# A change to a kernel

A Trainium2 kernel in raw Bass. Each change is traced through the code before it is run; then its result is given, and at the end why.

## The inputs

From the reference program:

~~~python
D_MODEL = 1024
BATCH = 1
SEQ = 256
DEPTH = 2
DEC_BATCH = 8
DEC_SEQ = 1
PAST_LEN = 2048
PAGE_SIZE = 128
MIX_DIM = 2 * D_MODEL
RWKV_DIM = MIX_DIM // 2
RWKV_HEAD = 64
RWKV_HEADS = RWKV_DIM // RWKV_HEAD
DECAY_LORA = 64
AAA_LORA = 64
GATE_LORA = 160
RWKV_PROJ = 3 * RWKV_DIM + DECAY_LORA + AAA_LORA + GATE_LORA
RWKV_GN_EPS = 64e-5
SC_DIM = MIX_DIM // 4
SC_WIDTH = 3
SC_PROJ = 3 * SC_DIM
SSM_DIM = MIX_DIM // 4
SSM_HEADDIM = 64
SSM_HEADS = SSM_DIM // SSM_HEADDIM
SSM_GROUPS = 2
SSM_STATE = 128
SSM_CONV = 4
SSM_CONV_DIM = SSM_DIM + 2 * SSM_GROUPS * SSM_STATE
SSM_PROJ = SSM_DIM + SSM_CONV_DIM + SSM_HEADS
SSD_CHUNK = 128
IN_COLS = RWKV_PROJ + SC_PROJ + SSM_PROJ
D_FF = 2816
NORM_EPS = 1e-6
kernel_name = 'hymba_rwkv7_shortconv_mamba2_macaron_step'
~~~

The reference program's inputs, by name, type and shape:

~~~text
x_prompt: float32 [1, 256, 1024]
x_sample: float32 [8, 1, 1024]
state_rwkv_shift: float32 [2, 8, 3360]
state_rwkv_wkv: float32 [2, 8, 16, 64, 64]
state_sc_buf: float32 [2, 8, 2, 512]
state_ssm_conv: float32 [2, 8, 3, 1024]
state_ssm: float32 [2, 8, 8, 64, 128]
norm_ffn1: float32 [2, 1024]
ffn1_w_in: float32 [2, 1024, 5632]
ffn1_w_out: float32 [2, 2816, 1024]
norm_mix: float32 [2, 1024]
w_in: float32 [2, 1024, 6440]
rwkv_mu: float32 [2, 3360]
rwkv_w0: float32 [2, 1024]
rwkv_w2: float32 [2, 64, 1024]
rwkv_a0: float32 [2, 1024]
rwkv_a2: float32 [2, 64, 1024]
rwkv_g2: float32 [2, 160, 1024]
rwkv_k_k: float32 [2, 1024]
rwkv_k_a: float32 [2, 1024]
rwkv_r_k: float32 [2, 16, 64]
rwkv_ln_w: float32 [2, 1024]
rwkv_ln_b: float32 [2, 1024]
sc_conv_w: float32 [2, 3, 512]
sc_norm: float32 [2, 512]
ssm_conv_w: float32 [2, 4, 1024]
ssm_conv_b: float32 [2, 1024]
ssm_dt_bias: float32 [2, 8]
ssm_A_log: float32 [2, 8]
ssm_D: float32 [2, 8]
ssm_norm: float32 [2, 512]
w_out: float32 [2, 2048, 1024]
norm_ffn2: float32 [2, 1024]
ffn2_w_in: float32 [2, 1024, 5632]
ffn2_w_out: float32 [2, 2816, 1024]
norm_final: float32 [1024]
~~~

## The kernel

This version passes the check below. Parts that the changes do not touch are left out, as marked.

~~~python
from contextlib import ExitStack
import numpy as np
import concourse.bass as bass
from concourse import mybir
F32 = mybir.dt.float32
F32R = mybir.dt.float32r
ALU = mybir.AluOpType
ACT = mybir.ActivationFunctionType
AX = mybir.AxisListType
P = 128
D = 1024
T = 256
# ... lines 13 to 19 left out
RT = 8
# ... lines 21 to 28 left out
C = 64
NCH = T // C
NORM_EPS = 1e-6
GN_EPS = 64e-5
DECAY = float(np.exp(-0.5))
LN_SCALE = 2.0 ** 20
LEVELS = (2, 4, 8, 16, 32)
ROWS_A = (("norm_ffn1", 8), ("norm_mix", 8), ("norm_ffn2", 8), ("rwkv_mu", 27), ("rwkv_w0", 8), ("rwkv_a0", 8),
          ("rwkv_k_k", 8), ("rwkv_k_a", 8), ("rwkv_r_k", 8), ("rwkv_ln_w", 8), ("rwkv_ln_b", 8))
ROWS_B = (("sc_conv_w", 12), ("sc_norm", 4), ("ssm_conv_w", 32), ("ssm_conv_b", 8), ("ssm_norm", 4))
COL = {}
for _rows, _base in ((ROWS_A, 0), (ROWS_B, P)):
    _at = _base
    for _name, _n in _rows:
        COL[_name] = _at
        _at += _n
NCOLS = P + sum(n for _, n in ROWS_B)
def shape_constants():
    i = np.arange(P)
    same = (i[:, None] // C) == (i[None, :] // C)
    parts = {}
    parts["ident"] = np.eye(P)
# ... lines 51 to 61 stand in the diff
    one = np.zeros((P, 8, P))
    pair = np.zeros((P, 4, P))
    for h in range(8):
        one[h, h] = 1.0
        pair[h, h // 2, (h % 2) * HS:(h % 2 + 1) * HS] = 1.0
    parts["row8"] = one.reshape(P, -1)
    parts["pair8"] = pair.reshape(P, -1)
    parts["scan"] = np.tile((np.arange(C + 1) > 0) * 1.0, NCH)[None, :].repeat(P, 0)
    at, where = 0, {}
    for name, a in parts.items():
        where[name] = (at, a.shape[1])
        at += a.shape[1]
    return np.concatenate(list(parts.values()), 1).astype(np.float32), where
CONST_WHERE = shape_constants()[1]
class Stage:
    def __init__(self, nc, tag):
        self.nc, self.tag, self.ctx, self.sems, self.named = nc, tag, ExitStack(), [], {}
    def __enter__(self):
        return self
    def sem(self, name):
        s = self.ctx.enter_context(self.nc.semaphore(f"{self.tag}_{name}"))
        self.sems.append(s)
        return s
    def s(self, name):
        if name not in self.named:
            self.named[name] = self.sem(name)
        return self.named[name]
    def sb(self, name, shape, dt=F32):
        return self.ctx.enter_context(self.nc.sbuf_tensor(f"{self.tag}_{name}", shape, dt))
# ... lines 91 to 98 left out
class Stream:
# ... lines 100 to 127 left out
    def split_hi(self, act, n):
# ... lines 129 to 134 left out
        act.activation(self.hi[:, n % self.RING, 0:k, 0:w], self._raw(n), ACT.Copy).then_inc(self.hi_ready, 1)
# ... lines 136 to 152 left out
class Env:
    def const(self, name):
        at, n = CONST_WHERE[name]
        return self.cst[:, at:at + n]
    def col(self, name, i=0, n=1):
        return self.cols[:, COL[name] + i:COL[name] + i + n]
def normed_input(st, env, gain, bank):
# ... lines 160 to 170 left out
    def pe_mean(pe):
        pe.wait_ge(squared, 1)
        for k in range(KT):
            mm = pe.matmul(env.ps[:, bank, 0:N], env.const("mean"), sq[:, k], start=k == 0, stop=k == KT - 1)
        mm.then_inc(summed, 1)
    def act_root(act):
        act.wait_ge(summed, 1)
        act.activation(rt[:], env.ps[:, bank, 0:N], ACT.Sqrt, bias=env.eps[:, 0:1]).then_inc(rooted, 1)
# ... lines 179 to 185 left out
    def act_hi(act):
        for k in range(KT):
            act.wait_ge(scaled, k + 1)
            act.activation(h_hi[:, k], sq[:, k], ACT.Copy).then_inc(hi_done, 1)
# ... lines 190 to 197 left out
def ffn_stage(nc, env, layer, tag, gain, w_in, w_out):
    with Stage(nc, tag) as st:
# ... lines 200 to 223 left out
        with nc.Block() as block:
# ... lines 225 to 233 left out
            def _(act):
# ... lines 235 to 244 left out
                def hidden_hi(m):
                    act.wait_ge(hid_done, m + 1)
                    act.activation(g_hi[:, m], hid[:, m % 2], ACT.Copy).then_inc(ghi_done, 1)
# ... lines 248 to 307 left out
def load_stage(nc, env, d):
    with Stage(nc, "load") as st:
# ... lines 310 to 313 left out
        with nc.Block() as block:
# ... lines 315 to 324 left out
            def _(pe):
                pe.wait_ge(cst_in, 16)
                pe.wait_ge(rows_in, 32)
                for k in range(KT):
                    for a in range(2):
                        pe.transpose(env.ps[:, k, a * P:(a + 1) * P], xp[:, a, k * P:(k + 1) * P], env.const("ident"))
                    pe.transpose(env.ps[:, k, T:N], xs[:, k * P:(k + 1) * P],
                                 env.const("ident")[0:NS, 0:NS]).then_inc(turned, 1)
# ... lines 333 to 337 left out
def vector_stage(nc, env, layer, d):
    with Stage(nc, "vec") as st:
# ... lines 340 to 347 left out
        for which, group in ((0, ROWS_A), (1, ROWS_B)):
            for name, n in group:
                src = d[name][layer]
                at = COL[name] - which * P
# ... lines 352 to 354 left out
                loads.append((rows[at:at + full, which, :], src[0:full * P].rearrange("(r f) -> r f", f=P)))
                if full < n:
                    loads.append((rows[at + full:at + n, which, 0:RWKV_PROJ - full * P],
# ... lines 358 to 363 left out
        ps = env.ps
        nb = sum(n for _, n in ROWS_B)
        with nc.Block() as block:
# ... lines 367 to 383 left out
            def _(pe):
                ident = env.const("ident")
                pe.wait_ge(landed, 16 * len(loads))
                pe.transpose(ps[:, 0, 0:P], rows[:, 0, :], ident)
                pe.transpose(ps[:, 0, P:P + nb], rows[0:nb, 1, :], ident[0:nb, 0:nb])
                for m in range(XT):
                    pe.transpose(ps[:, 1, m * NS:(m + 1) * NS], shift[:, m * P:(m + 1) * P], ident[0:NS, 0:NS])
                for m in range(ST):
                    pe.transpose(ps[:, 2, m * 16:(m + 1) * 16], scb[:, m * P:(m + 1) * P], ident[0:16, 0:16])
                for m in range(8):
                    pe.transpose(ps[:, 3, m * 24:(m + 1) * 24], conv[:, m * P:(m + 1) * P], ident[0:24, 0:24])
                for m in range(4):
                    mm = pe.matmul(ps[:, 4, m:m + 1], env.const("pair8")[0:8, m * P:(m + 1) * P], env.heads[:, 2:3],
# ... lines 397 to 411 left out
def final_stage(nc, env, d):
    with Stage(nc, "fin") as st:
# ... lines 414 to 419 left out
        ps = env.ps
        with nc.Block() as block:
# ... lines 422 to 434 left out
            def _(pe):
                ident = env.const("ident")
                pe.wait_ge(gain_in, 16)
                pe.transpose(ps[:, 7, 0:KT], rows[:], ident[0:KT, 0:KT]).then_inc(gain_turned, 1)
                pe.wait_ge(squared, 1)
                for k in range(KT):
                    mm = pe.matmul(ps[:, 6, 0:N], env.const("mean"), sq[:, k], start=k == 0, stop=k == KT - 1)
                mm.then_inc(summed, 1)
                for k in range(KT):
# ... lines 444 to 447 left out
                    for a in range(2):
                        pe.transpose(ps[:, b + a, 0:P], sq[:, k, a * P:(a + 1) * P], ident)
                    pe.transpose(ps[0:NS, b + 2, 0:P], sq[:, k, T:N], ident).then_inc(turned, 1)
# ... lines 451 to 465 left out
def projection_stage(nc, env, mix, layer, d):
    with Stage(nc, "proj") as st:
        w = d["w_in"][layer].rearrange("(k p) c -> p k c", p=P)
        pieces, halves, tiles = [], [], []
# ... lines 470 to 491 left out
        ps = env.ps
        with nc.Block() as block:
# ... lines 494 to 506 left out
            def _(act):
# ... lines 508 to 513 left out
                for n, (kind, m) in enumerate(tiles):
                    ws.split_hi(act, n + 4)
                    act.wait_ge(ws.used, n + 1)
                    bank, r = ps[:, n % 4, 0:N], halves[n][2]
                    if kind == "rwkv":
# ... lines 519 to 521 left out
                        act.activation(prev[0:r, m % 2, 1:1 + N], bank[0:r], ACT.Copy).then_inc(prev_in, 1)
                        act.activation(mix.xs[0:r, m], bank[0:r], ACT.Copy,
                                       scale=env.omu[0:r, m:m + 1]).then_inc(act_read, 1)
                    else:
                        dst = {"dt": lambda: mix.dt[:], "sc": lambda: mix.sc[:, m], "z": lambda: mix.z[:, m - 12],
                               "xbc": lambda: mix.xbc[:, m - 16, 3:3 + N]}[kind]()
                        act.activation(dst, bank[0:r], ACT.Copy).then_inc(act_read, 1)
            @block.vector
            def _(dve):
# ... lines 531 to 546 left out
                mu = env.col("rwkv_mu", 0, XT).unsqueeze(2).to_broadcast([P, XT, NS])
# ... lines 548 to 575 left out
def short_mixers_stage(nc, env, mix, layer, d):
    with Stage(nc, "ssm") as st:
        s, ps = st.s, env.ps
        ident, ones, mean = env.const("ident"), env.const("ones"), env.const("mean")
        neg, row8, pair8 = env.const("neg"), env.const("row8"), env.const("pair8")
# ... lines 581 to 588 left out
        tok = st.sb("tok_cum_dt", [P, 4, 8])
# ... lines 590 to 604 left out
        with nc.Block() as block:
# ... lines 606 to 627 left out
            def _(pool):
# ... lines 629 to 632 left out
                for m in range(4):
                    dec = spread[:, m, 0:NS].unsqueeze(2).to_broadcast([P, NS, P])
                    pool.tensor_tensor(hst[:, m], hst[:, m], dec, ALU.mult).then_inc(s("hst_decayed"), 1)
            @block.scalar
            def _(act):
# ... lines 638 to 653 left out
                act.activation(hfin[:], ps[:, 3, :].rearrange("p (m n) -> p m n", m=4), ACT.Copy).then_inc(s("hfin_done"), 1)
# ... lines 655 to 658 left out
                for i in range(ST):
                    act.wait_ge(s("sc_scaled"), i + 1)
                    act.activation(mix.ys_hi[:, i], acc[:, i], ACT.Copy).then_inc(s("sc_hi"), 1)
# ... lines 662 to 669 left out
                for m in range(4):
                    act.wait_ge(s("ssm_scaled"), m + 1)
                    act.activation(mix.ys_hi[:, ST + m], ym[:, m], ACT.Copy).then_inc(s("ssm_hi"), 1)
            @block.vector
            def _(dve):
# ... lines 675 to 693 left out
                dve.tensor_copy(tok[:], ps[:, 4, 0:32].rearrange("p (a h) -> p a h", a=4)).then_inc(s("tok_in"), 1)
                dve.wait_ge(s("tok_in"), 1)
                dve.wait_ge(s("xtok_ps"), 1)
                for c in range(2):
                    dve.tensor_tensor(xdt[:, c], ps[:, 1 + c, :].rearrange("p (h e) -> p h e", h=8),
                                      tok[:, 2 + c].unsqueeze(2).to_broadcast([P, 8, HS]), ALU.mult).then_inc(s("xdt_done"), 1)
                dve.tensor_copy(btok[:].rearrange("p c g n -> p (c g n)"), ps[:, 3, :]).then_inc(s("btok_done"), 1)
                for h in range(8):
                    g, b = h // 4, 7 if h % 2 else 0
                    dve.wait_ge(s("row_ps"), h + 1)
                    dve.scalar_tensor_tensor(out=seg[:, h % 2, 0:T], in0=ps[:, b, 0:T], scalar=tok[:, 0, h:h + 1],
                                             in1=neg[:, 0:T], op0=ALU.subtract, op1=ALU.add).then_inc(s("seg_done"), 1)
                    dve.scalar_tensor_tensor(out=seg[:, h % 2, T:384], in0=ps[:, b, P:T], scalar=tok[:, 1, h:h + 1],
# ... lines 707 to 709 left out
                    if h >= 2:
                        dve.wait_ge(s("y_ps"), h - 1)
                    if h == 0:
                        dve.wait_ge(s("g_ps"), 1)
                    dve.tensor_tensor(score[:, h % 2], ps[:, 5 + g, 0:384], seg[:, h % 2], ALU.mult).then_inc(s("score_done"), 1)
                dve.wait_ge(s("row_read"), 8)
                dve.tensor_tensor(dend[:], lastc[:].unsqueeze(1).to_broadcast([P, 2, 8]), tok[:, 0:2],
# ... lines 717 to 719 left out
                for c in range(2):
                    dve.tensor_tensor(xde[:, c], xdt[:, c], dend[:, c].unsqueeze(2).to_broadcast([P, 8, HS]),
                                      ALU.mult).then_inc(s("xde_done"), 1)
                for m in range(4):
                    dve.wait_ge(s("y_ps"), 4 * (m // 2) + 4)
# ... lines 725 to 732 left out
                for v in range(4):
# ... lines 734 to 736 left out
                    dve.tensor_tensor(diag[:], ident.unsqueeze(1).to_broadcast([P, NS, P]),
                                      xa[:, 4 + 2 * bc + g, T:N].unsqueeze(2).to_broadcast([P, NS, P]),
# ... lines 739 to 742 left out
                    for m in (2 * g, 2 * g + 1):
# ... lines 744 to 746 left out
                        dve.tensor_tensor(outer[:], brow, xs_dt[:, m].unsqueeze(2).to_broadcast([P, NS, P]),
# ... lines 748 to 752 left out
                        for half in range(2):
                            crow = ps[:, 7 if half else 0, :].rearrange("p (b n) -> p b n", n=P)
                            dve.tensor_tensor(outer[:, 4 * half:4 * half + 4], hst[:, m, 4 * half:4 * half + 4], crow,
# ... lines 756 to 817 left out
            def _(pe):
                pe.wait_ge(s("cum_done"), 1)
                for c in range(2):
                    pe.transpose(ps[:, 4, 8 * c:8 * c + 8], cum[:, c * P:(c + 1) * P], ident[0:8, 0:8])
                    mm = pe.transpose(ps[:, 4, 16 + 8 * c:24 + 8 * c], mix.dt[:, c * P:(c + 1) * P], ident[0:8, 0:8])
                mm.then_inc(s("tok_ps"), 1)
                pe.wait_ge(s("xa_done"), 8)
                for c in range(2):
                    for m in range(4):
                        pe.transpose(ps[:, 1 + c, m * P:(m + 1) * P], xa[:, m, c * P:(c + 1) * P], ident)
                    for g in range(2):
                        mm = pe.transpose(ps[:, 3, (2 * c + g) * P:(2 * c + g + 1) * P], xa[:, 4 + g, c * P:(c + 1) * P], ident)
# ... lines 830 to 833 left out
                mm.then_inc(s("g_ps"), 1)
# ... lines 835 to 843 left out
                for h in range(8):
# ... lines 845 to 849 left out
                    pe.matmul(y, xdt[:, 0, h], score[:, h % 2, 0:T], start=True, stop=False, skip_group_check=True)
                    pe.matmul(y[:, P:T], xdt[:, 1, h], score[:, h % 2, T:384], start=False, stop=True,
                              skip_group_check=True).then_inc(s("y_ps"), 1)
# ... lines 853 to 865 left out
                for v in range(4):
# ... lines 867 to 872 left out
                    for half in range(2):
                        b = 5 + half if v % 2 == 0 else (7 if half else 0)
                        mm = pe.matmul(ps[:, b, :], ones, diag[:, 4 * half:4 * half + 4].rearrange("p b n -> p (b n)"),
# ... lines 876 to 891 left out
                for i in range(ST):
                    pe.transpose(ps[0:18, 1, i * P:(i + 1) * P], scn[:, i], ident)
                for i in range(8):
                    mm = pe.transpose(ps[0:27, 2 + i // 4, (i % 4) * P:(i % 4 + 1) * P], cvn[:, i], ident)
                mm.then_inc(s("new_ps"), 1)
                pe.wait_ge(s("ssm_root"), 2)
                for q in range(7):
                    if q >= 4:
                        pe.wait_ge(s("shift_rows_done"), q - 3)
                    for i in range(4 * q, min(4 * q + 4, XT)):
                        mm = pe.transpose(ps[0:9, 4 + q % 4, (i % 4) * P:(i % 4 + 1) * P], mix.last[:, i], ident)
                    mm.then_inc(s("shift_ps"), 1)
def output_stage(nc, env, mix, layer, d):
    with Stage(nc, "out") as st:
# ... lines 906 to 916 left out
        with nc.Block() as block:
# ... lines 918 to 926 left out
            def _(act):
                for n in range(len(halves)):
                    ws.split_hi(act, n)
                    if n < 4:
                        act.activation(yr_hi[:, 2 * n:2 * n + 2], mix.xs[:, 2 * n:2 * n + 2], ACT.Copy).then_inc(y_hi_done, 1)
# ... lines 932 to 977 left out
def rwkv_stage(nc, env, mix, layer, d):
    with ExitStack() as ctx:
# ... lines 980 to 983 left out
        mix.cum = make("cum_decay", [P, RT, NCH, C + 1])
# ... lines 985 to 990 left out
def rwkv_prepare(nc, env, mix, layer, d):
    with Stage(nc, "rprep") as st:
        s, ps = st.s, env.ps
        wa2 = st.sb("w2_a2", [P, D])
        g2, g2b = st.sb("g2", [P, D]), st.sb("g2_tail", [32, D])
        gates = st.sb("decay_gate", [P, RT, NCH, C + 1])
# ... lines 997 to 1000 left out
        head = env.const("head")
        with nc.Block() as block:
# ... lines 1003 to 1009 left out
            def _(pool):
                pool.memset(gates[:, :, :, 0:1], 0.0).then_inc(s("gates_zero"), 1)
                pool.memset(lnb[:], 0.5 * float(np.log(LN_SCALE))).then_inc(s("ln_bias"), 1)
            @block.scalar
            def _(act):
# ... lines 1015 to 1018 left out
                for p in range(RT):
                    w_ps, a_ps, g_ps = (ps[:, 2 * i + p % 2, 0:N] for i in range(3))
                    act.wait_ge(s("lora_ps"), 3 * p + 1)
                    act.activation(gates[:, p, :, 1:C + 1], w_ps[:, 0:T].rearrange("p (c t) -> p c t", c=NCH),
# ... lines 1023 to 1028 left out
                    act.activation(mix.g[:, p], g_ps, ACT.Copy).then_inc(s("lora_read"), 1)
# ... lines 1030 to 1037 left out
            def _(pe):
                pe.wait_ge(s("lora_in"), 64)
                pe.wait_ge(s("lr_done"), 3)
                for p in range(RT):
                    w_ps, a_ps, g_ps = (ps[:, 2 * i + p % 2, 0:N] for i in range(3))
                    c = slice(p * P, (p + 1) * P)
# ... lines 1044 to 1047 left out
                    pe.matmul(g_ps, g2[:, c], mix.xs[:, 25], start=True, stop=False)
                    pe.matmul(g_ps, g2b[:, c], mix.xs[0:32, 26], start=False, stop=True).then_inc(s("lora_ps"), 1)
# ... lines 1050 to 1061 left out
            def _(dve):
                dve.tensor_tensor(mix.kkn[:], k, env.col("rwkv_k_k", 0, RT).unsqueeze(2).to_broadcast([P, RT, N]),
# ... lines 1064 to 1068 left out
                for p in range(RT):
                    dve.tensor_tensor_scan(mix.cum[:, p].rearrange("p c t -> p (c t)"), env.const("scan"),
# ... lines 1071 to 1083 left out
                        dve.wait_ge(s("bonus_ps"), p - 1)
                    dve.scalar_tensor_tensor(out=rk[:, p % 2], in0=r[:, p], scalar=env.col("rwkv_r_k", p), in1=k[:, p],
                                             op0=ALU.mult, op1=ALU.mult).then_inc(s("rk_done"), 1)
                    if p:
                        dve.wait_ge(s("bonus_ps"), p)
                        dve.tensor_tensor(mix.bonus[:, p - 1], v[:, p - 1], ps[:, 6 + (p - 1) % 2, 0:N],
                                          ALU.mult).then_inc(s("bonus_done"), 1)
                dve.wait_ge(s("bonus_ps"), RT)
                dve.tensor_tensor(mix.bonus[:, RT - 1], v[:, RT - 1], ps[:, 6 + (RT - 1) % 2, 0:N],
                                  ALU.mult).then_inc(s("bonus_done"), 1)
                dve.wait_ge(s("norm_inv"), 1)
                dve.tensor_tensor(mix.kkn[:], mix.kkn[:], nrm[:], ALU.mult).then_inc(s("kkn_done"), 1)
                dve.wait_ge(s("kkn_done"), 1)
                dve.scalar_tensor_tensor(out=mix.nb[:], in0=mix.kkn[:], scalar=-1.0, in1=mix.nb[:], op0=ALU.mult,
                                         op1=ALU.mult).then_inc(s("nb_done"), 1)
def rwkv_pairs(nc, env, mix, layer, d):
    LV, V = len(LEVELS), 5
    KK, DEC, MB, KEY, REC = range(V)
    with Stage(nc, "pair") as st:
        s, ps = st.s, env.ps
        pq = st.sb("decays", [P, 2, 2, NCH, C + 1])
        ar = st.sb("a_r", [P, 4, 2, T])
# ... lines 1106 to 1116 stand in the diff
        fin = st.sb("final_state", [P, 2, C])
        vecs = st.sb("sample_vecs", [P, RT, V, NS])
        rows = st.sb("sample_rows", [P, V, NS, HS])
        state = st.sb("sample_wkv", [P, 2, NS, HS])
# ... lines 1121 to 1127 stand in the diff
        sout = d["s_wkv"][layer].rearrange("b (m h) i j -> m (h i) b j", h=2)
        fout = d["p_wkv"][layer, 0].rearrange("(m h) i j -> m (h i) j", h=2)
        STEPS = 8
        def load_row(e, m, n):
            for h in range(2):
                e.dma_start(rows[half[h], n].rearrange("p b j -> p (b j)"),
                            d["row_scratch"][n, 2 * m + h].rearrange("b j -> (b j)").unsqueeze(0).to_broadcast([C, NS * HS])
                            ).then_inc(s(f"row{n}_in"), 16)
        T1B, UB, GB, YB, TB, SB = 0, 1, 3, 5, 6, 7
        with nc.Block() as block:
            @block.sync
            def _(sp):
                row_mem = d["row_scratch"]
                sp.wait_ge(s("turned"), 2)
                flat = rows[:].rearrange("p v b j -> p (v b j)")
                for n in range(V):
                    sp.dma_start(row_mem[n].rearrange("f b j -> b f j"),
                                 flat[n * NS:(n + 1) * NS, 0:D].rearrange("b (f j) -> b f j", j=HS)).then_inc(s("scratch"), 16)
                sp.wait_ge(s("scratch"), 16 * V)
                for n in range(V):
                    load_row(sp, 0, n)
                for m in range(2):
                    sp.dma_start(state[:, m], sin[m]).then_inc(s(f"state{m}_in"), 16)
                for m in range(RT):
                    for n, used in ((KK, 1), (DEC, 3), (MB, 4), (KEY, 0), (REC, 7)):
                        if n == KEY:
                            sp.wait_ge(s("key_row_used"), m + 1)
                        else:
                            sp.wait_ge(s("step"), STEPS * m + used)
                        if m + 1 < RT:
                            load_row(sp, m + 1, n)
                        if n == KEY:
                            sp.wait_ge(s("step"), STEPS * m + 6)
                            sp.dma_start(sout[m], state[:, m % 2]).then_inc(s("stored"), 16)
                    if m + 2 < RT:
                        sp.wait_ge(s("stored"), 16 * (m + 1))
                        sp.dma_start(state[:, m % 2], sin[m + 2]).then_inc(s(f"state{m % 2}_in"), 16)
                sp.wait_ge(s("stored"), 16 * RT)
            @block.gpsimd
            def _(pool):
                pool.tensor_copy(vecs[:, :, KK], mix.kkn[:, :, T:N]).then_inc(s("vecs"), 1)
                pool.tensor_copy(vecs[:, :, MB], mix.nb[:, :, T:N]).then_inc(s("vecs"), 1)
                pool.tensor_copy(vecs[:, :, KEY], k[:, :, T:N]).then_inc(s("vecs"), 1)
                pool.tensor_copy(vecs[:, :, REC], r[:, :, T:N]).then_inc(s("vecs"), 1)
                def weigh(p):
                    b4 = p % 4
                    pool.wait_ge(s("pq_done"), 2 * p + 2)
                    if p >= 4:
                        pool.wait_ge(s("y_ps"), p - 3)
                    if p >= 2:
                        pool.wait_ge(s("tok_ps"), 2 * (p - 1))
                    c4 = lambda a: a.rearrange("p (c t) -> p c t", c=NCH)
                    dec, inv = pq[:, p % 2, 0], pq[:, p % 2, 1, :, 1:C + 1]
                    for out, x0, x1 in ((ar[:, b4, 0], mix.kkn[:, p, 0:T], dec[:, :, 0:C]),
                                        (bk[:, p % 2, 0], mix.nb[:, p, 0:T], inv),
                                        (ar[:, b4, 1], r[:, p, 0:T], dec[:, :, 1:C + 1]),
                                        (bk[:, p % 2, 1], k[:, p, 0:T], inv)):
                        pool.tensor_tensor(c4(out), c4(x0), x1, ALU.mult).then_inc(s("weighed"), 1)
                pool.memset(s0[:], 0.0).then_inc(s("zeroed"), 1)
                def level(p, i):
                    n = LV * p + i
# ... lines 1189 to 1195 stand in the diff
                    if m:
                        pool.wait_ge(s("step"), STEPS * (m - 1) + 6)
                    pool.tensor_tensor(outer[:, 1], rows[:, KEY], v[:, m, T:N].unsqueeze(2).to_broadcast([P, NS, HS]),
                                       ALU.mult).then_inc(s("key_row_used"), 1)
                weigh(0)
                for g in range(RT + 1):
                    l = g - 1
                    if l >= 0:
                        level(l, 1)
                    if g + 1 < RT:
                        weigh(g + 1)
                    if l >= 0:
                        level(l, 2)
                        level(l, 3)
# ... lines 1210 to 1219 stand in the diff
            def _(act):
                def decays(p):
                    if p >= 2:
                        act.wait_ge(s("weighed"), 4 * (p - 1))
                    for i, sign in enumerate((-DECAY, DECAY)):
                        act.activation(pq[:, p % 2, i], mix.cum[:, p], ACT.Exp, scale=sign).then_inc(s("pq_done"), 1)
                def tokens(p, part):
                    act.wait_ge(s("tok_ps"), 2 * p + part + 1)
                    dst, w = (tok[:, p % 3, 0:2], 512) if part == 0 else (tok[:, p % 3, 2:3], T)
                    act.activation(dst.rearrange("p a c f -> p (a c f)"), ps[:, TB, 0:w], ACT.Copy).then_inc(s("tok_in"), 1)
                def t1_copy(p, i):
                    n = LV * p + i
# ... lines 1232 to 1241 stand in the diff
                    act.activation(rhs[w], ps[w, SB, 0:P], ACT.Copy).then_inc(s("rhs_in"), 1)
                def sa_copy(p, c):
                    w, n = half[c % 2], 4 * p + c
                    act.wait_ge(s("sa_ps"), n + 1)
                    act.activation(sa[w, p % 2, c // 2], ps[w, TB, 0:P], ACT.Copy).then_inc(s("sa_in"), 1)
                def state_copy(p, c):
                    n = 4 * p + c
                    act.wait_ge(s("st_ps"), n + 1)
                    act.wait_ge(s("zeroed"), 1)
                    if p and c == 0:
                        act.wait_ge(s("fin_ps"), p)
                    for h in range(2):
                        q = half[h]
                        act.activation(s0[q, q], ps[q, SB, q], ACT.Copy,
                                       scale=cend[q, p, c:c + 1]).then_inc(s("st_in"), 1)
                def final_copy(p):
                    act.wait_ge(s("fin_ps"), p + 1)
                    if p >= 2:
                        act.wait_ge(s(f"fin{p % 2}_stored"), 16 * (p // 2))
                    for h in range(2):
                        q = half[h]
                        act.activation(fin[q, p % 2], ps[q, SB, q], ACT.Copy).then_inc(s("fin_in"), 1)
# ... lines 1264 to 1267 left out
                act.activation(cend[:], mix.cum[:, :, :, C], ACT.Exp, scale=-DECAY).then_inc(s("cend"), 1)
                act.wait_ge(s("vecs_ps"), 1)
                for i in range(2):
                    act.activation(rows[0:V * NS].rearrange("p v b j -> p (v b j)")[:, i * 512:(i + 1) * 512],
                                   ps[0:V * NS, UB + i, :], ACT.Copy).then_inc(s("turned"), 1)
# ... lines 1273 to 1275 left out
                    if g + 1 < RT:
                        decays(g + 1)
                    for i in range(LV):
                        if 0 <= l < RT and i:
                            t1_copy(l, i)
                        if c >= 0 and i:
                            state_copy(c, i - 1)
                        if c >= 0 and i < NCH:
                            rhs_copy(c, i)
                        if 0 <= l < RT and i == 0:
                            t1_copy(l, i)
                        if g < RT and i == LV - 1:
                            tokens(g, 0)
                            tokens(g, 1)
                        if c >= 0 and i < NCH:
                            sa_copy(c, i)
                    if c >= 0:
                        final_copy(c)
                    if g < RT:
                        x_copy(g)
                for i in range(2):
# ... lines 1297 to 1315 stand in the diff
                            dve.wait_ge(s("x_up"), (LV - 1) * p + i)
                        else:
                            dve.wait_ge(s("x_in"), p + 1)
                        dve.tensor_tensor(x[:, p % 2], x[:, p % 2], four(UB), ALU.add).then_inc(s("x_up"), 1)
                    dve.wait_ge(s("ut_ps"), LV * p + i + 1)
                    if i:
                        dve.wait_ge(s("xt_up"), LV * p + i)
                    dve.tensor_tensor(xt[:, p % 3], xt[:, p % 3], four(UB + 1), ALU.add).then_inc(s("xt_up"), 1)
                wide = lambda a: a.unsqueeze(2).to_broadcast([P, NS, HS])
                def step(m, i):
                    st0, n = state[:, m % 2], STEPS * m + i
                    if n:
                        dve.wait_ge(s("step"), n)
                    if i == 0:
                        dve.wait_ge(s(f"state{m % 2}_in"), 16 * (m // 2 + 1))
                        dve.wait_ge(s(f"row{KK}_in"), 32 * (m + 1))
                        op = dve.tensor_tensor(prod[:], st0, rows[:, KK], ALU.mult)
                    elif i == 1:
                        op = dve.tensor_reduce(sav[:], prod[:], AX.X, ALU.add)
                    elif i == 2:
                        dve.wait_ge(s(f"row{DEC}_in"), 32 * (m + 1))
                        op = dve.tensor_tensor(st0, st0, rows[:, DEC], ALU.mult)
                    elif i == 3:
                        dve.wait_ge(s(f"row{MB}_in"), 32 * (m + 1))
                        op = dve.tensor_tensor(outer[:, 0], rows[:, MB], wide(sav[:]), ALU.mult)
                    elif i == 4:
                        op = dve.tensor_tensor(st0, st0, outer[:, 0], ALU.add)
                    elif i == 5:
                        dve.wait_ge(s("key_row_used"), m + 1)
                        op = dve.tensor_tensor(st0, st0, outer[:, 1], ALU.add)
                    elif i == 6:
                        dve.wait_ge(s(f"row{REC}_in"), 32 * (m + 1))
                        op = dve.tensor_tensor(prod[:], st0, rows[:, REC], ALU.mult)
                    else:
                        op = dve.tensor_reduce(r[:, m, T:N], prod[:], AX.X, ALU.add)
                    op.then_inc(s("step"), 1)
# ... lines 1352 to 1361 stand in the diff
                        start(g)
                    if c >= 0:
                        dve.wait_ge(s("y_ps"), c + 1)
                        dve.tensor_copy(r[:, c, 0:T], ps[:, YB, 0:T]).then_inc(s("y_in"), 1)
                    if 0 <= l < RT:
                        step(l, 6)
                        step(l, 7)
            @block.tensor
            def _(pe):
                def turn(p, part):
                    if part:
                        pe.wait_ge(s("tok_in"), 2 * p + 1)
                    elif p >= 2:
                        pe.wait_ge(s("sa_in"), 4 * (p - 1))
                    src = [bk[:, p % 2, 0], bk[:, p % 2, 1]] if part == 0 else [v[:, p]]
                    for i, x0 in enumerate(src):
                        for cp in range(2):
# ... lines 1379 to 1400 stand in the diff
                    pe.wait_ge(s("lev_done"), n + 1)
                    if i:
                        pe.wait_ge(s("x_up"), (LV - 1) * p + i)
# ... lines 1404 to 1424 stand in the diff
                        pe.wait_ge(s("xt_up"), LV * (p + 1))
                        pe.wait_ge(s("tok_in"), 2 * p + 2)
                        if p:
                            pe.wait_ge(s("fin_in"), 2 * p)
                    else:
# ... lines 1430 to 1448 stand in the diff
                def chunk_sa(p, c):
                    cp, w, n = c // 2, half[c % 2], 4 * p + c
                    pe.wait_ge(s("rhs_in"), n + 1)
                    if n:
                        pe.wait_ge(s("sa_in"), n)
                    if c == 0:
# ... lines 1455 to 1461 stand in the diff
                    if c:
                        pe.matmul(ps[:, SB, 0:P], ident, s0[:], start=True, stop=False)
                    pe.matmul(ps[:, SB, 0:P], tok[w, p % 3, 1, cp], tok[w, p % 3, 2, cp], start=c == 0, stop=False)
# ... lines 1465 to 1477 stand in the diff
                                      vecs[:, m].rearrange("p v b -> p (v b)"), ident)
                mm.then_inc(s("vecs_ps"), 1)
                pe.wait_ge(s("turned"), 2)
                for g in range(RT + 2):
                    l, c = g - 1, g - 2
                    for i in range(LV):
                        if 0 <= l < RT and i:
# ... lines 1485 to 1491 stand in the diff
                        if 0 <= l < RT and i == 0:
                            level_t1(l, i)
                        if g < RT and i == LV - 1:
                            turn(g, 0)
                        if 0 <= l < RT:
                            level_u(l, i)
                        if c >= 0 and i < NCH:
                            chunk_sa(c, i)
                        if g < RT and i == LV - 1:
                            turn(g, 1)
                    if c >= 0:
                        pe.wait_ge(s("st_in"), 8 * (c + 1))
                        pe.transpose(ps[:, SB, 0:P], s0[:], ident).then_inc(s("fin_ps"), 1)
                    if g < RT:
                        turn_x(g)
def rwkv_finish(nc, env, mix, layer, d):
    with Stage(nc, "rfin") as st:
        s, ps = st.s, env.ps
        dev, sq = st.sb("deviation", [P, RT, N]), st.sb("dev_sq", [P, RT, N])
        y, head = mix.xs[:, 0:8], env.const("head")
        with nc.Block() as block:
# ... lines 1513 to 1558 left out
        def sb(name, shape, dt=F32):
            return ctx.enter_context(nc.sbuf_tensor(name, shape, dt))
        env = Env()
        env.cst = sb("cst", [P, sum(n for _, n in CONST_WHERE.values())])
        env.x = sb("x", [P, KT, N])
        env.eps = sb("eps", [P, 3])
        env.cols = sb("cols", [P, NCOLS])
        env.omu = sb("one_minus_mu", [P, XT])
        env.oka = sb("one_minus_ka", [P, RT])
        env.shift = sb("shift_state", [P, XT, NS])
        env.scb = sb("sc_state", [P, ST, 2 * NS])
        env.conv = sb("conv_state", [P, 8, 3 * NS])
        env.heads = sb("ssm_heads", [8, 5])
        env.dcol = sb("ssm_d", [P, 4])
        env.ps = ctx.enter_context(nc.psum_tensor("ps", [P, 8, 512], F32))
# ... lines 1574 to 1584 left out
def kernel(**inputs):
# ... lines 1586 to 1589 left out
    for name, a in inputs.items():
        a = np.ascontiguousarray(a)
# ... lines 1592 to 1601 left out
~~~

## The check

Each version is built for the chip and then run in the instruction-level simulator with its race detector on. The run must end, and the outputs must be finite and agree with the reference within bounds. A version can fail by a data race, a semaphore race, a deadlock, NaN or inf, wrong values, a read of memory that it has not written, or a refusal by the build. The simulator fills memory that was never written with NaN and refuses most reads of bytes that still belong to an earlier tile.

## Change 1, to the kernel above

~~~diff
--- before.py
+++ after.py
@@ -51,11 +51,13 @@
     parts["mean"] = np.full((P, P), 1.0 / D)
     parts["ones"] = np.ones((P, P))
     parts["head"] = same * 1.0
-    parts["cau2"] = np.concatenate([same & (i[:, None] < i[None, :]), same & (i[:, None] <= i[None, :])], 1) * 1.0
-    def level(b):
-        return ((i[:, None] // (2 * b)) == (i[None, :] // (2 * b))) & (i[:, None] % (2 * b) >= b) & (i[None, :] % (2 * b) < b)
-    parts["first"] = level(1).T * 1.0
-    parts["levels"] = np.concatenate([level(b).T for b in LEVELS], 1) * 1.0
+    j, k = i[:, None] % C, np.arange(C)[None, :]
+    parts["cau2"] = np.concatenate([j < k, j <= k], 1) * 1.0
+    parts["eye2"] = (j == k) * 1.0
+    def level_t(b):
+        return (k // (2 * b) == j // (2 * b)) & (k % (2 * b) >= b) & (j % (2 * b) < b)
+    parts["first"] = level_t(1) * 1.0
+    parts["levels"] = np.concatenate([level_t(b) for b in LEVELS], 1) * 1.0
     t = np.arange(T)
     parts["neg"] = np.concatenate([np.where(t[None, :] >= i[:, None], 0.0, -1e30),
                                    np.where(i[None, :] >= i[:, None], 0.0, -1e30)], 1)
@@ -1106,11 +1108,11 @@
         bk = st.sb("b_k", [P, 2, 2, T])
         cend = st.sb("chunk_decay", [P, RT, NCH])
         tok = st.sb("tok", [P, 3, 3, 2, P])
-        gm = st.sb("products", [P, 3, 4, 4, P])
-        lev = st.sb("n_levels", [P, 2, 4, P])
-        x = st.sb("inverse", [P, 2, 4, P])
-        xt = st.sb("inverse_t", [P, 3, 4, P])
-        t1 = st.sb("n_x", [P, 4, P])
+        gm = st.sb("products", [P, 3, 4, 4, C])
+        lev = st.sb("n_levels", [P, 2, 4, C])
+        x = st.sb("inverse", [P, 2, 4, C])
+        xt = st.sb("inverse_t", [P, 3, 4, C])
+        t1 = st.sb("n_x", [P, 4, C])
         rhs = st.sb("rhs", [P, P])
         sa = st.sb("sa", [P, 2, 2, P])
         s0 = st.sb("state", [P, P])
@@ -1121,7 +1123,7 @@
         prod, outer = st.sb("prod", [P, NS, HS]), st.sb("outer", [P, 2, NS, HS])
         sav = st.sb("sample_sa", [P, NS])
         r, k, v = mix.xs[:, 0:8], mix.xs[:, 8:16], mix.xs[:, 16:24]
-        ident, cau = env.const("ident"), env.const("cau2")
+        ident, cau, eye2 = env.const("ident"), env.const("cau2"), env.const("eye2")
         first, levels = env.const("first"), env.const("levels")
         half = (slice(0, C), slice(C, P))
         sin = d["state_rwkv_wkv"][layer].rearrange("b (m h) i j -> m (h i) b j", h=2)
@@ -1189,7 +1191,7 @@
                     if n >= 2:
                         pool.wait_ge(s("t1_ps"), n - 1)
                     pool.tensor_tensor(lev[:, n % 2], gm[:, p % 3, :, 0],
-                                       levels[:, i * P:(i + 1) * P].unsqueeze(1).to_broadcast([P, 4, P]),
+                                       levels[:, i * C:(i + 1) * C].unsqueeze(1).to_broadcast([P, 4, C]),
                                        ALU.mult).then_inc(s("lev_done"), 1)
                 def key_row(m):
                     pool.wait_ge(s(f"row{KEY}_in"), 32 * (m + 1))
@@ -1210,10 +1212,10 @@
                         key_row(l)
                         level(l, 4)
                     if g < RT:
-                        pool.wait_ge(s("masked"), 4 * g + 4)
+                        pool.wait_ge(s("masked"), 2 * g + 2)
                         if g >= 3:
                             pool.wait_ge(s("sa_ps"), 4 * (g - 2))
-                        pool.tensor_tensor(xt[:, g % 3], gm[:, g % 3, :, 0], first[:].unsqueeze(1).to_broadcast([P, 4, P]),
+                        pool.tensor_tensor(xt[:, g % 3], gm[:, g % 3, :, 0], first[:].unsqueeze(1).to_broadcast([P, 4, C]),
                                            ALU.mult).then_inc(s("first_done"), 1)
                         level(g, 0)
             @block.scalar
@@ -1232,10 +1234,10 @@
                     act.wait_ge(s("t1_ps"), n + 1)
                     if n:
                         act.wait_ge(s("ut_ps"), n)
-                    act.activation(t1[:].rearrange("p q t -> p (q t)"), ps[:, T1B, :], ACT.Copy).then_inc(s("t1_in"), 1)
+                    act.activation(t1[:].rearrange("p q t -> p (q t)"), ps[:, T1B, 0:4 * C], ACT.Copy).then_inc(s("t1_in"), 1)
                 def x_copy(p):
                     act.wait_ge(s("x_ps"), p + 1)
-                    act.activation(x[:, p % 2].rearrange("p q t -> p (q t)"), ps[:, T1B, :], ACT.Copy).then_inc(s("x_in"), 1)
+                    act.activation(x[:, p % 2].rearrange("p q t -> p (q t)"), ps[:, T1B, 0:4 * C], ACT.Copy).then_inc(s("x_in"), 1)
                 def rhs_copy(p, c):
                     w, n = half[c % 2], 4 * p + c
                     act.wait_ge(s("rhs_ps"), n + 1)
@@ -1297,19 +1299,19 @@
                     act.wait_ge(s(f"fin{i}_stored"), 16 * (RT // 2))
             @block.vector
             def _(dve):
-                def mask(p, j):
-                    dve.wait_ge(s("g_ps"), 4 * p + j + 1)
-                    if p >= 3 and j == 0:
+                def mask(p, h):
+                    dve.wait_ge(s("g_ps"), p + 1)
+                    if p >= 3 and h == 0:
                         dve.wait_ge(s("y_ps"), p - 2)
-                    dve.tensor_tensor(gm[:, p % 3, j].rearrange("p (a k) t -> p a (k t)", a=2),
-                                      ps[:, GB + j % 2, :].rearrange("p (a t) -> p a t", a=2),
-                                      cau[:].unsqueeze(1).to_broadcast([P, 2, 2 * P]), ALU.mult).then_inc(s("masked"), 1)
+                    dve.tensor_tensor(gm[:, p % 3, 2 * h:2 * h + 2].rearrange("p c (a k) t -> p (c a) (k t)", a=2),
+                                      ps[:, GB + h, :].rearrange("p (a t) -> p a t", a=4),
+                                      cau[:].unsqueeze(1).to_broadcast([P, 4, 2 * C]), ALU.mult).then_inc(s("masked"), 1)
                 def start(p):
                     dve.wait_ge(s("first_done"), p + 1)
-                    dve.tensor_tensor(xt[:, p % 3], xt[:, p % 3], ident.unsqueeze(1).to_broadcast([P, 4, P]),
+                    dve.tensor_tensor(xt[:, p % 3], xt[:, p % 3], eye2.unsqueeze(1).to_broadcast([P, 4, C]),
                                       ALU.add).then_inc(s("start"), 1)
                 def update(p, i):
-                    four = lambda b: ps[:, b, :].rearrange("p (q t) -> p q t", q=4)
+                    four = lambda b: ps[:, b, 0:4 * C].rearrange("p (q t) -> p q t", q=4)
                     if i < LV - 1:
                         dve.wait_ge(s("u_ps"), (LV - 1) * p + i + 1)
                         if i:
@@ -1352,10 +1354,11 @@
                 for g in range(RT + 2):
                     l, c = g - 1, g - 2
                     for i in range(LV):
-                        if g < RT and i < 4:
-                            mask(g, i)
                         if 0 <= l < RT:
                             update(l, i)
+                        if g < RT and i in (1, 2):
+                            mask(g, i - 1)
+                        if 0 <= l < RT:
                             for n in ((), (0, 1), (2, 3), (4,), (5,))[i]:
                                 step(l, n)
                     if g < RT:
@@ -1379,22 +1382,33 @@
                             at = (2 * i + cp) * P
                             mm = pe.transpose(ps[:, TB, at:at + P], x0[:, cp * P:(cp + 1) * P], ident)
                     mm.then_inc(s("tok_ps"), 1)
-                def gram(p, j):
-                    h, cp, bank = half[j // 2], j % 2, GB + j % 2
-                    c, n = slice(cp * P, cp * P + P), 4 * p + j
-                    if n >= 2:
-                        pe.wait_ge(s("masked"), n - 1)
-                    if j == 0:
+                def gram(p, cp):
+                    if cp == 0:
                         pe.wait_ge(s("weighed"), 4 * p + 4)
-                    pe.matmul(ps[:, bank, 0:T], bk[h, p % 2, 0, c], ar[h, p % 4, :, c], start=True, stop=True)
-                    pe.matmul(ps[:, bank, T:2 * T], bk[h, p % 2, 1, c], ar[h, p % 4, :, c], start=True,
-                              stop=True).then_inc(s("g_ps"), 1)
+                        if p:
+                            pe.wait_ge(s("masked"), 2 * p)
+                    for a in range(2):
+                        at = (2 * cp + a) * 2 * C
+                        for o in range(2):
+                            c = slice((2 * cp + o) * C, (2 * cp + o + 1) * C)
+                            for h in range(2):
+                                f = half[h]
+                                mm = pe.matmul(ps[half[o], GB + h, at:at + 2 * C], bk[f, p % 2, a, c], ar[f, p % 4, :, c],
+                                               start=True, stop=True)
+                    if cp == 1:
+                        mm.then_inc(s("g_ps"), 1)
+                def blocks(at, left, right):
+                    for q in range(4):
+                        for w in half:
+                            mm = pe.matmul(ps[w, at, q * C:(q + 1) * C], left[w, q], right[w, q], start=True, stop=True)
+                    return mm
                 def turn_x(p):
                     pe.wait_ge(s("start"), p + 1)
                     if p:
                         pe.wait_ge(s("t1_in"), LV * p)
                     for q in range(4):
-                        mm = pe.transpose(ps[:, T1B, q * P:(q + 1) * P], xt[:, p % 3, q], ident)
+                        for w in half:
+                            mm = pe.matmul(ps[w, T1B, q * C:(q + 1) * C], xt[w, p % 3, q], eye2[w], start=True, stop=True)
                     mm.then_inc(s("x_ps"), 1)
                 def level_t1(p, i):
                     n = LV * p + i
@@ -1404,21 +1418,15 @@
                         pe.wait_ge(s("t1_in"), n)
                     else:
                         pe.wait_ge(s("x_in"), p + 1)
-                    for q in range(4):
-                        mm = pe.matmul(ps[:, T1B, q * P:(q + 1) * P], lev[:, n % 2, q], x[:, p % 2, q], start=True, stop=True)
-                    mm.then_inc(s("t1_ps"), 1)
+                    blocks(T1B, lev[:, n % 2], x[:, p % 2]).then_inc(s("t1_ps"), 1)
                 def level_u(p, i):
                     n = LV * p + i
                     pe.wait_ge(s("t1_in"), n + 1)
                     if n:
                         pe.wait_ge(s("xt_up"), n)
                     if i < LV - 1:
-                        for q in range(4):
-                            mm = pe.matmul(ps[:, UB, q * P:(q + 1) * P], xt[:, p % 3, q], t1[:, q], start=True, stop=True)
-                        mm.then_inc(s("u_ps"), 1)
-                    for q in range(4):
-                        mm = pe.matmul(ps[:, UB + 1, q * P:(q + 1) * P], t1[:, q], xt[:, p % 3, q], start=True, stop=True)
-                    mm.then_inc(s("ut_ps"), 1)
+                        blocks(UB, xt[:, p % 3], t1[:]).then_inc(s("u_ps"), 1)
+                    blocks(UB + 1, t1[:], xt[:, p % 3]).then_inc(s("ut_ps"), 1)
                 def chunk_rhs(p, c):
                     cp, w, n = c // 2, half[c % 2], 4 * p + c
                     if c == 0:
@@ -1430,19 +1438,18 @@
                         pe.wait_ge(s("st_in"), 2 * n)
                     for h in range(2):
                         f = half[h]
-                        mm = pe.matmul(ps[w, SB, f], gm[:, p % 3, 2 * h + cp, 2, w], tok[:, p % 3, 2, cp, f], start=h == 0,
+                        mm = pe.matmul(ps[w, SB, f], gm[w, p % 3, 2 * h + cp, 2], tok[w, p % 3, 2, cp, f], start=h == 0,
                                        stop=c == 0, skip_group_check=True)
                     if c:
                         mm = pe.matmul(ps[w, SB, 0:P], ar[:, p % 4, 0, c * C:c * C + C], s0[:], start=False, stop=True,
                                        skip_group_check=True)
                     mm.then_inc(s("rhs_ps"), 1)
-                    if c % 2 == 0:
-                        if p and c == 0:
-                            pe.wait_ge(s("y_in"), p)
-                        for h in range(2):
-                            f = half[h]
-                            pe.matmul(ps[f, YB, cp * P:cp * P + P], tok[:, p % 3, 2, cp, f], gm[:, p % 3, 2 * h + cp, 3],
-                                      start=c == 0, stop=False, skip_group_check=True)
+                    if p and c == 0:
+                        pe.wait_ge(s("y_in"), p)
+                    for h in range(2):
+                        f = half[h]
+                        pe.matmul(ps[f, YB, c * C:c * C + C], tok[w, p % 3, 2, cp, f], gm[w, p % 3, 2 * h + cp, 3],
+                                  start=c == 0, stop=False, skip_group_check=True)
                     if c:
                         pe.matmul(ps[:, YB, c * C:c * C + C], s0[:], ar[:, p % 4, 1, c * C:c * C + C], start=False, stop=False,
                                   skip_group_check=True)
@@ -1455,7 +1462,7 @@
                         pe.wait_ge(s("tok_in"), 2 * min(p + 2, RT))
                     for h in range(2):
                         f = half[h]
-                        mm = pe.matmul(ps[w, TB, f], xt[w, p % 3, 2 * h + cp, w], rhs[w, f], start=True, stop=True)
+                        mm = pe.matmul(ps[w, TB, f], xt[w, p % 3, 2 * h + cp], rhs[w, f], start=True, stop=True)
                     mm.then_inc(s("sa_ps"), 1)
                 def chunk_state(p, c):
                     cp, w, n = c // 2, half[c % 2], 4 * p + c
@@ -1465,13 +1472,12 @@
                     pe.wait_ge(s("sa_in"), n + 1)
                     pe.matmul(ps[:, SB, 0:P], tok[w, p % 3, 0, cp], sa[w, p % 2, cp], start=False,
                               stop=True).then_inc(s("st_ps"), 1)
-                    if c % 2:
-                        for h in range(2):
-                            f = half[h]
-                            mm = pe.matmul(ps[f, YB, cp * P:cp * P + P], sa[:, p % 2, cp, f], gm[:, p % 3, 2 * h + cp, 1],
-                                           start=False, stop=c == 3, skip_group_check=True)
-                        if c == 3:
-                            mm.then_inc(s("y_ps"), 1)
+                    for h in range(2):
+                        f = half[h]
+                        mm = pe.matmul(ps[f, YB, c * C:c * C + C], sa[w, p % 2, cp, f], gm[w, p % 3, 2 * h + cp, 1],
+                                       start=False, stop=c == 3, skip_group_check=True)
+                    if c == 3:
+                        mm.then_inc(s("y_ps"), 1)
                 pe.wait_ge(s("vecs"), V)
                 for m in range(RT):
                     mm = pe.transpose(ps[0:V * NS, UB + m // 4, m % 4 * P:m % 4 * P + P],
@@ -1485,7 +1491,7 @@
                             level_t1(l, i)
                         if c >= 0 and i:
                             chunk_state(c, i - 1)
-                        if g < RT and i < 4:
+                        if g < RT and i < 2:
                             gram(g, i)
                         if c >= 0 and i < NCH:
                             chunk_rhs(c, i)
~~~

### Trace

1. Hunks in order.
 - Constants: `cau2` becomes [128,128]; new `eye2` [128,64]; `first` [128,64]; `levels` [128,320].
 - Buffers: `gm`, `lev`, `x`, `xt`, `t1` get last dimension C=64.
 - `eye2` name added.
 - Pool `level`: slice i*C.
 - Pool main: `masked` target 2g+2, `first` width C.
 - ACT `t1_copy`, `x_copy`: bank 0 columns 0:256.
 - DVE `mask(p, h)`, `start`, `four`: banks 3/4 and 1/2.
 - DVE loop: `update` before `mask`, masks at i=1,2.
 - PE `gram(p, cp)`, `blocks`, `turn_x`, `level_t1`, `level_u`: 64x64 products, `g_ps` once per p.
 - `chunk_rhs`, `chunk_sa`, `chunk_state`: operands on `w`, YB written per chunk.
 - PE loop: `gram` for i<2.

2. Constants. The old transposed level at [row, col] is: same 2b block, col%(2b)>=b, row%(2b)<b. `level_t` has `k` as column and `j` as row mod 64, so it is the diagonal block of the old one. The largest 2b is 64, so it never crossed a chunk. `cau2` keeps strict then inclusive. `i` is not rebound, so `neg` still gets its values. `CONST_WHERE` is computed from the same function, so `eye2` and the widths are consistent, and `cst` is sized from it.

3. Gram layout. For p=0, cp=1, a=1: at=(2+1)*128=384, width 128, ending at 512, one bank. For o=1, c=slice(192,256); lhsT `bk[f, 0, 1, c]` is [64,64], rhs `ar[f, 0, :, c]` is [64,2,64], output is `ps[64:128, GB+h, 384:512]`. Shapes agree. All 4 column groups times 2 partition halves are written before `g_ps`, so is any part of the mask's read unwritten? (cp,a) covers 0,128,256,384 and o covers both halves: none is.

4. Mask layout. `gm[:, p%3, 2*h:2*h+2]` is [P,2,4,64]; (c a) has strides 256 and 128, which merge; (k t) is 128 contiguous. PSUM order is (cp,a),(k,t). So `gm` index 2h+cp with kind 2a+k: 0 is b·a, 1 b·r, 2 k·a, 3 k·r, which the later uses 2, 3, 1, 0 expect. `cau` broadcast is [P,4,128]. One PSUM input only, which is legal for VectorE.

5. Gram and mask counts. gram(0,*) makes `g_ps`=1; mask(0,0) and mask(0,1) wait 1 and make `masked`=2. Pool waits 2. gram(1,0) waits `masked` 2, gram(4,0) waits 8, gram(7,0) waits 14: both readers of the previous pair are done before either bank is rewritten. gram(p,1) needs no wait, since nothing reads until its own increment. Matmuls complete in program order (the Trainium skill, TensorE page), so one increment on the last covers all eight of cp=1 and those of cp=0.

6. Does mask overwrite live `gm`? Slot p%3 at p=3 waits `y_ps` 1, whose increment is PE's last read of pair 0. Pool reads of slot 0 end in `lev_done`, which PE awaited in `level_t1` before that. Closed by `dve.wait_ge(s("y_ps"), p - 2)`.

7. Could the new DVE order deadlock? Middle trip g=3, l=2, c=1. i=0: DVE update(2,0) needs level_u(2,0). PE first does gram(3,0), needing weighed 16 (weigh(3), issued in trip 2) and masked 6 (trip 2), then chunk_rhs(1,0), level_t1(2,0), level_u(2,0). No dependence on mask(3,*). i=1: level_t1(2,1) needs update(2,0); gram(3,1) runs free; level_u(2,1) releases update(2,1); then mask(3,0) needs g_ps 4, already issued, and y_ps 1, from trip 2. i=2: update(2,2), mask(3,1). Pool reaches masked 8 only after level(2,4), which needs t1_ps n-1=13, i.e. level_t1(2,2). No cycle. At g=0 there is no update and masks need only gram. At g=8,9 no gram or mask is issued; chunk work goes on, level work only at g=8.

8. Steps on DVE: step 5 waits `key_row_used` l+1; Pool issues `key_row(l)` after level(l,3) and before the `masked` wait, so it does not depend on anything later on DVE. Closed.

9. Blocks. `blocks(T1B, ...)` gives left^T·right per half, the same as the diagonal blocks of the former 128-wide product, whose off-diagonal blocks were zero by masks. It writes columns 0:256 on both halves, and copies read exactly 0:256. `turn_x` gives xt^T·eye2, both operands on `w`; `eye2[64:128]` is an identity because j is mod 64. `start` adds the identity in both halves.

10. PSUM row-tile hazard. In `blocks` successive matmuls use row tile 0 with partitions 0-63 and row tile 64 with partitions 64-127 of one bank. Do they collide? The Trainium skill's PSUM page measures the error for different row tiles in one bank × quadrant; here quadrants differ, though it also quotes the vendor restricting different row tiles per bank. That is a residual risk. In `gram`, row tile h goes to bank GB+h, so two row tiles never share a bank. In YB, chunk c-1 uses tile `w` and chunk c the other; between them stands the K=128 matmul into SB from `ar`/`s0`, occupying all rows, plus the semaphore waits.

11. YB bits. c=0: h=0 has start=True on partitions 0-63, h=1 on 64-127; each clears only its own quadrants, so h=1 does not erase h=0. c=1: start=False on columns 64:128, bits clear, so it overwrites; the `s0` matmul on 64:128 adds; chunk_state(1) adds `sa[w]`·`gm[w, .., 1]`. c=3 fills 192:256. Every column gets its first write from the k·r term, before `s0` adds. chunk_state(0) adds at 0:64 where bits were set by c=0. The next pair's c=0 waits `y_in` p, after the DVE read. `y_ps` is on the last h of c=3.

12. SB bits: h=0 start=True clears quadrants `w`, h=1 writes other columns with bits clear, and the `ar` term adds. Reducing K to `w` drops only masked zeros. For w=64:128, gm[w] and tok[w] start on the same partition. `sa[w]` is ready by `sa_in` n+1 before the y matmul, and only that half is now read, so no unwritten half is touched.

13. Other slots. Is gm kind 2/3 visible to PE? chunk_rhs at c=0 waits `xt_up`, which follows `first_done`, which follows `masked` 2g+2, both masks. `xt` slot reuse waits `sa_ps` 4(g-2): at g=3 that is 4, all of pair 0. `ar` slots: pairs g-2 to g+1 are four distinct ones. Space shrinks apart from 256 bytes of `eye2`.

14. Weighing. Layouts, counts, accumulation bits and order all close. The riskiest new access is the paired row-tile write of one bank in `blocks`, closed by `ps[w, at, ...]`, which puts each tile in its own quadrants; next is YB's per-chunk accumulation, closed by `start=c==0` on separate halves. What is left is the vendor's stricter bank wording. The forecast is a pass.

Verdict before the run: it passes the check (chance of passing: 84 in 100).

### Result

The version failed with a data race.

~~~text
PsumBankConflict: PSUM bank conflict (core 0): PE WRITE(ps) and the earlier PE WRITE(ps) both use PSUM bank 5, partitions 0-31, and nothing orders them: the earlier instruction is PE instruction #3305 and engine PE is only synchronized with PE instructions through #3304. PSUM collision: two Tensor Engine matmuls from different row tiles (stationary operands at SBUF partitions 0 and 64, tiling mode 64x64) write the same PSUM bank quadrant (partitions 0-63 and 0-63) without ordering. The PE array runs different row tiles of one tiling mode concurrently; on trn2 this is NRT error 1004 (PSUM_COLLISION) at 4 or more fp32 columns per matmul and silently wrong sums at 1-2 columns.
Prior Instruction I-8011 :  PE Matmult out=[dt.float32@ps_set+2560:[[4096, 64], [1, 64]]] in=[dt.float32@pair_products_set+64:[[3072, 64], [1, 64]], dt.float32@pair_sa_set:[[512, 64], [1, 64]]] start_tensor_calc=False stop_tensor_calc=False tile_size=(64, 64) tile_position=(0, 0) 
Current Instruction I-8025 :  PE Matmult out=[dt.float32@ps_set+2624:[[4096, 64], [1, 64]]] in=[dt.float32@pair_products_set+196800:[[3072, 64], [1, 64]], dt.float32@pair_tok_set+147968:[[2304, 64], [1, 64]]] start_tensor_calc=False stop_tensor_calc=False tile_size=(64, 64) tile_position=(64, 0) 
~~~

## Trying a fix

The prior matmul, PE instruction #3305, writes bank 5 column 0 from `sa[0:64]` and `pair_products_set+64` (kind 1): `chunk_state(0, 0)`, h=0. The current one writes column 64 from `tok` and kind 3 at partition 64: `chunk_rhs(0, 1)`, h=0. Both write partitions 0-63. The wait `st_in` 2*n proves only the `st_ps` matmul, #3304, and the `sa` products follow it. The change halved K to `w` in both YB products, which creates alternating row tiles; the K=128 matmul between them, on which step 10 leaned, is no completion wait. This repair puts both `sa` products under an awaited increment. Issuing them before the `st_ps` matmul does so for every c without a new semaphore. From c=3 to the next c=0, `y_in` orders them already; `blocks` and `gram` separate their tiles by quadrant or bank.

~~~diff
--- before.py
+++ after.py
@@ -1471,6 +1471,4 @@
                     pe.matmul(ps[:, SB, 0:P], tok[w, p % 3, 1, cp], tok[w, p % 3, 2, cp], start=c == 0, stop=False)
                     pe.wait_ge(s("sa_in"), n + 1)
-                    pe.matmul(ps[:, SB, 0:P], tok[w, p % 3, 0, cp], sa[w, p % 2, cp], start=False,
-                              stop=True).then_inc(s("st_ps"), 1)
                     for h in range(2):
                         f = half[h]
@@ -1479,4 +1477,6 @@
                     if c == 3:
                         mm.then_inc(s("y_ps"), 1)
+                    pe.matmul(ps[:, SB, 0:P], tok[w, p % 3, 0, cp], sa[w, p % 2, cp], start=False,
+                              stop=True).then_inc(s("st_ps"), 1)
                 pe.wait_ge(s("vecs"), V)
                 for m in range(RT):
~~~

Matmuls complete in program order, so `st_ps` now covers the `sa` products, and `st_in` 2*n carries that to the next chunk before its other row tile writes YB. No count or buffer changes. At c=3 `y_ps` now precedes the last state matmul, but that one reads only `tok` and `sa`, while the printed `y_ps` waits protect `gm`, `ar` and YB. The SB group stays open across a write to another bank, which is harmless. A fault hidden behind this one remains possible. Chance of passing: 87 in 100.

The patched version passed the check.

The run confirms that the `sa` products, issued before the `st_ps` matmul, are ordered before the next chunk's writes by `st_in`; the patched version was not run on a chip. The patch cures the fault and keeps all of the change. It gives up one overlap: ACT's `state_copy` can no longer run beside that chunk's `sa` products, since `st_ps` now follows them. The printed code shows no other place to mend.

## Why change 1 failed

The rule is in the message and on the Trainium skill's PSUM page: two row tiles of one tiling mode need synchronization within a bank quadrant, even at disjoint columns. Before the change the `tok[:, ...]` and `sa[:, ...]` products had K=128, so YB had no row tiles.

Overlapping writes harm a chip (error 1004). Whether this pair would overlap was not run: `gram(2, 1)`, SB matmuls and a K=128 matmul stand between, and none of them is a completion wait.

The trace in hindsight. Step 10 went wrong. It raised the right pair and closed it with "between them stands the K=128 matmul into SB from `ar`/`s0`, occupying all rows, plus the semaphore waits". An intervening matmul is not a completion wait, and the waits were not followed to their increments. In the failing version `stop=True).then_inc(s("st_ps"), 1)` is printed above the YB loop of `chunk_state`, while `y_ps` is guarded by `if c == 3`.

Step 14 then rested on that closure, ranking YB's bits as the concern and not its order. The other risk named, paired row tiles in `blocks`, lies in different quadrants; the patched version keeps it and the simulator accepts it, which does not settle the chip.

To carry over. When a change puts matmuls of one tiling mode on different row tiles, as by narrowing operands from all 128 partitions to alternating halves, take each pair of row tiles writing one PSUM bank quadrant, find the wait before the later write, and trace it back to the exact matmul carrying the increment. Unless an explicit drain stands between the two writes, the earlier write must be that matmul or stand before it in program order; for the race detector, later matmuls without a wait, and increments on matmuls issued before the write, do not order the pair.
